# A change to a kernel

A Trainium2 kernel in raw Bass. Each change is traced through the code before it is run; then its result is given, and at the end why.

## The inputs

From the reference program:

~~~python
D_MODEL = 1024
BATCH = 1
SEQ = 256
DEPTH = 2
CHUNK = 64
N_MIXERS = 2
N_LAYERS_A = (DEPTH + 1) // 2
N_LAYERS_B = DEPTH // 2
SGU_BLOCK = 128
SGU_WIDTH = 2 * D_MODEL
SGU_GROUPS = 16
SGU_GROUP_DIM = SGU_WIDTH // SGU_GROUPS
RWKV_HEAD_DIM = 64
RWKV_HEADS = D_MODEL // RWKV_HEAD_DIM
DECAY_LORA = 64
AAA_LORA = 64
MV_LORA = 32
GATE_LORA = 128
FFN_HIDDEN = 4 * D_MODEL
RMS_EPS = 1e-6
LN_EPS = 1e-5
GN_EPS = 64e-5
DEPTH_2 = 1
ATTN_HEADS = 8
HEAD_DIM = 64
ATTN_WIDTH = ATTN_HEADS * HEAD_DIM
Q_BLOCK = 128
POOL_WINDOWS = (2, 4, 8, 16)
POOL_GROUPS = len(POOL_WINDOWS)
POOL_WIDTH = D_MODEL - ATTN_WIDTH
POOL_GROUP_DIM = POOL_WIDTH // POOL_GROUPS
IN_WIDTH = 3 * ATTN_WIDTH + ATTN_HEADS + POOL_WIDTH
N_EXPERT_GROUPS = 4
EXPERTS_PER_GROUP = 8
TOP_K_EXPERT = 2
D_EXPERT = 256
N_MOD = 6
EPS = 1e-6
NEG_INF = -1e30
FGATE_BIAS_INIT = 3.0
_drawn_inputs = setup_inputs
def setup_inputs(seed=0):
    out = dict(first_inputs(seed))
    for name, value in second_inputs(seed + 1).items():
        if name != "x":
            out[name + "_2"] = value
    return out
def setup_inputs(seed=0):
    import zlib
    import numpy as np
    out = dict(_drawn_inputs(seed))
    spreads = {}
    factors = {'sgu_b_in': 4.034,
     'sgu_ln_g': 3.485,
     'sgu_ln_b': 6.029,
     'rwkv_w_lora_a': 8.0,
     'rwkv_w_lora_b': 8.0,
     'rwkv_a0': 3.892,
     'rwkv_k_k': 4.035,
     'rwkv_k_a': 3.482,
     'rwkv_ln_g': 4.721,
     'rwkv_ln_b': 7.67,
     'norm_mix_g_2': 8.0,
     'norm_ffn_g_2': 4.723,
     'norm_final_g_2': 8.534,
     'b_fgate_2': 37.508,
     'pool_scale_2': 2.828,
     'b_router_group_2': 8.0,
     'b_router_expert_2': 8.0}
    for name, (base, spread) in spreads.items():
        noise = np.random.default_rng([zlib.crc32(name.encode()), seed]).standard_normal(out[name].shape)
        drawn = base * np.exp(spread * noise) if base else spread * noise
        out[name] = __import__('jax').numpy.asarray(drawn.astype(out[name].dtype))
    for name, factor in factors.items():
        out[name] = (out[name] * factor).astype(out[name].dtype)
    return out
~~~

## The kernel

This version passes the check below. Parts that the changes do not touch are left out, as marked.

~~~python
from contextlib import ExitStack
import numpy as np
import concourse.bass as bass
from concourse import mybir
F32 = mybir.dt.float32
F32R = mybir.dt.float32r
ALU = mybir.AluOpType
ACT = mybir.ActivationFunctionType
AX = mybir.AxisListType
P = 128
SEQ, D = 256, 1024
TT = SEQ // P
KT = D // P
# ... lines 14 to 16 left out
HEADS, HD = 16, 64
CH = 64
NCH = SEQ // CH
AH = 8
AW = AH * HD
PG = 4
# ... lines 23 to 35 left out
AHEAD = 3
SLOT = 2048
STAGES = [("sgu_v", 8), ("sgu_u", 8), ("sgu_out", 8), ("ffn0", 32), ("rwkv_k", 4), ("rwkv_r", 4),
          ("rwkv_v", 4), ("rwkv_o", 4), ("ffn1", 32), ("in2", 8), ("out2", 4)]
FIRST, PIECES = {}, 0
for _name, _count in STAGES:
    FIRST[_name] = PIECES
# ... lines 43 to 53 left out
CST, NCST = {}, 0
for _name, _count in CONSTS:
    CST[_name] = NCST
# ... lines 57 to 77 left out
    half = np.arange(P)[:, None] // HD
# ... lines 79 to 84 left out
def pool_matrices():
    out = np.zeros((PG, SEQ, SEQ), np.float32)
# ... lines 87 to 91 left out
    return np.ascontiguousarray(out.reshape(PG, TT, P, SEQ).transpose(2, 1, 0, 3))
def attention_constants():
    t, s = np.arange(P)[:, None], np.arange(P)[None, :]
    diag = np.where(s <= t, 0.0, NEG)
# ... lines 96 to 108 stand in the diff
          "rwkv_g_lora_a", "rwkv_g_lora_b", "final_norm_g", "norm_final_g_2",
          "b_ada_2"]
def build(nc, a, out):
    with ExitStack() as ctx:
        sems = {}
        def sem(name):
            if name not in sems:
                sems[name] = ctx.enter_context(nc.semaphore(name))
            return sems[name]
# ... lines 118 to 127 left out
        X = sb("X", TT * D)
        arena_at = where[0]
        arena = sb("arena", 11 * SLOT + SLOT // 2)
        cst = sb("cst", NCST)
# ... lines 132 to 136 left out
        zeros, zero_cols = zeros_bf[:, :], zeros_bf[:, 0:1].to_broadcast([P, 512])
        assert where[0] <= nc.sbuf_usable_end, where[0]
        Xv = X[:, :].rearrange("p (t d) -> p t d", t=TT)
        def slot(i, n=1):
            return arena[:, i * SLOT:(i + n) * SLOT]
        def slot_r(name, i, cols, skip=0):
            return sb(name, cols, F32R, at=arena_at + 4 * (i * SLOT + skip))
        def tiles(ap, k=KT):
            return ap.rearrange("p (k t) -> p k t", k=k)
# ... lines 146 to 148 left out
        def colv(name, j):
            return col[:, COL[name] + j:COL[name] + j + 1]
        ident = cc("ident")
# ... lines 152 to 161 left out
        gst = small[:, 128:224]
# ... lines 163 to 166 left out
        HhT, HlT = tiles(Hh[:, :]), tiles(Hl[:, :])
# ... lines 168 to 196 left out
        MASKED = {"Arb": (r_Arb, "incl_upper", 8), "Aak": (r_Aak, "strict_upper", 16), "Ark": (r_Ark, "incl_upper", 16)}
        MATRIX_STEPS = [("M", 0, 0), ("B", 0, 2), ("M", 1, 6), ("B", 1, 0), ("K", 0, 4), ("K", 1, 0)]
# ... lines 199 to 202 left out
        NR = NG + EXPERTS
        W_SMALL = KT * AH + KT * NR + PG * P
        B_SMALL = AH + NR
        s_w = slot(1)[:, 0:W_SMALL]
        s_b = slot(1)[:, W_SMALL:W_SMALL + B_SMALL]
# ... lines 208 to 210 left out
        w_pool = s_w[:, KT * (AH + NR):].rearrange("p (g n) -> p g n", g=PG)
        causal = s_c[:, 0:3 * P]
        cum = s_c[:, 3 * P:3 * P + TT * SEQ].rearrange("p (t n) -> p t n", t=TT)
        f_cols = s_c[:, 3 * P + TT * SEQ:]
# ... lines 215 to 219 left out
        finrow_first, finrow = arena[:, 11 * SLOT:11 * SLOT + D], slot(10)[:, 0:D]
        scaled_x = tiles(slot(9), TT)
        rstd_first = scr[:, 80:82]
        ss_first, std_first, eps_first = scr[:, 82:84], scr[:, 84:86], scr[:, 86:88]
# ... lines 224 to 239 stand in the diff
        iota = small[:, 384:640]
        slots12 = scr[:, 0:4].rearrange("p (w t) -> p w t", w=2)
        wslot = scr[:, 128:132].rearrange("p (b n) -> p b n", b=2)
        G12 = slot(8)[:, 0:4 * QUAD].rearrange("p (w t n) -> p w t n", w=2, t=TT)
        Gw = [slot(8)[:, (4 + 2 * b) * QUAD:(6 + 2 * b) * QUAD] for b in range(2)]
        token_weight = [arena[:, 11 * SLOT + 204 + 2 * w:11 * SLOT + 206 + 2 * w] for w in range(2)]
        Grs = [slot_r(f"Gr{b}", 9, TT * QUAD, TT * QUAD * b) for b in range(2)]
        GrT = [tiles(g[:, :], TT) for g in Grs]
        scatter = [slot_r(f"scatter{b}", 9, TT * QUAD, TT * QUAD * (b + 2)) for b in range(2)]
        picked = [tiles(slot(4 + b)) for b in range(2)]
# ... lines 250 to 264 left out
        C2h, C2l = slot_r("C2h", 8, SLOT), slot_r("C2l", 9, SLOT)
        C2hT, C2lT = tiles(C2h[:, :]), tiles(C2l[:, :])
        ro = arena[:, 11 * SLOT:11 * SLOT + D]
        ps = ctx.enter_context(nc.psum_tensor("ps", [P, 8, 512], F32))
# ... lines 269 to 277 left out
        hi_done, lo_done, used = sem("hi_done"), sem("lo_done"), sem("pieces_done")
# ... lines 279 to 300 left out
        def _(sp):
            def load(n, src, i=None, k=KT, per=0):
                if i is not None:
                    sp.wait_ge(lo_done, i * per + (n - RING + 1))
                elif n >= RING:
                    sp.wait_ge(*low_of(n - RING))
                sp.dma_start(piece(raw, n, k), src).then_inc(raw_in[n % RING], 16)
            sp.dma_start(Xv[:, 0, :], a["x"][0][0:P, :]).then_inc(sem("x_in0"), 16)
            sp.dma_start(ident, a["consts"][:, CST["ident"]:CST["ident"] + P]).then_inc(sem("ident_in"), 16)
# ... lines 310 to 364 left out
                ada_loads(1, i)
            w = krows(a["w_in_2"][0])
            for c in range(8):
# ... lines 368 to 378 stand in the diff
            def pair_loads(v, b, gate_up_free, down_free):
                sp.wait_ge(sem("gate_up_mm"), gate_up_free)
                for j in range(2):
                    for s_ in range(2):
                        expert_part(j, b + s_, v[s_])
                sp.wait_ge(sem("down_mm"), down_free)
                for s_ in range(2):
                    expert_part(2, b + s_, v[s_])
            for b in range(4):
                for j in range(3):
# ... lines 389 to 391 left out
                    else:
                        sp.wait_ge(used, PIECES - RING + n % RING + 1)
# ... lines 394 to 411 left out
        def _(pool):
            def lo(n, i=None):
                pool.wait_ge(hi_done, n + 1 if i is None else i * RING + (n + 1))
                pool.tensor_tensor(wlo[n % RING][:, :], raw[n % RING][:, :],
                                   whi[n % RING][:, :].bitcast(F32), ALU.subtract).then_inc(lo_done, 1)
# ... lines 417 to 422 left out
            pool.wait_ge(used, FIRST["rwkv_o"])
            for ap, odd in ((r_X, 1), (r_Y, 0)):
                pool.tensor_copy(ap.rearrange("p t h (s two) -> p (t h) s two", two=2)[:, :, :, odd],
                                 cc("ident64").rearrange("p (s two) -> p s two", two=2)[:, :, odd].unsqueeze(1
                                 ).to_broadcast([P, TT * HEADS, CH // 2])).then_inc(sem("Q_zero"), 1)
            for lv in range(1, 5):
                pool.memset(r_Q[lv].rearrange("p t h s -> p (t h s)"), 0.0).then_inc(sem("Q_zero"), 1)
            for name in ("Arb", "Aak", "Ark"):
                dst, mask, copied = MASKED[name]
# ... lines 432 to 445 left out
        def _(act):
            def hi(n, i=0, per=0):
                if isinstance(i, int):
                    n += per * i
                    if n >= PIECES:
                        return
                    act.wait_ge(raw_in[n % RING], 16 * (n // RING + 1))
                    if n >= RING:
                        act.wait_ge(used, n - RING + 1)
                else:
                    act.wait_ge(raw_in[n % RING], i * (16 * per // RING) + 16 * (n // RING + 1))
                    act.wait_ge(used, i * per + (n - RING + 1))
                act.activation(whi[n % RING][:, :], raw[n % RING][:, :], ACT.Copy).then_inc(hi_done, 1)
# ... lines 459 to 462 left out
                        act.wait_ge(sem("zeros"), 1)
# ... lines 464 to 480 left out
            act.wait_ge(sem("zeros"), 1)
# ... lines 482 to 553 left out
            def rwkv():
# ... lines 555 to 617 left out
                for q in range(4):
                    act.activation(r_ktm[:, q // 2, by_heads(q), :], turned(4 + q).rearrange("p (h s) -> p h s", h=8),
                                   ACT.Copy).then_inc(sem("turned"), 1)
                for q in range(4):
                    act.activation(r_AU[:, q // 2, by_heads(q), 0, :], turned(8 + q).rearrange("p (h s) -> p h s", h=8),
                                   ACT.Copy).then_inc(sem("turned"), 1)
# ... lines 624 to 626 left out
                for q in range(4):
                    src = turned(16 + q).rearrange("p (f n) -> p f n", f=2)
# ... lines 629 to 631 left out
                for q in range(4):
                    act.activation(r_AU[:, q // 2, by_heads(q), 1, :], turned(20 + q).rearrange("p (h s) -> p h s", h=8),
                                   ACT.Copy).then_inc(sem("turned"), 1)
# ... lines 635 to 642 left out
                for b in range(4):
# ... lines 644 to 646 left out
                    act.activation(gst[:, 32 + 8 * b:40 + 8 * b], gst[:, 64 + 8 * b:72 + 8 * b], ACT.Sqrt, bias=gn_eps,
                                   scale=1.0 / HD).then_inc(sem("gn_std"), 1)
# ... lines 649 to 655 left out
            def gates_and_mixer():
# ... lines 657 to 661 left out
                for t in range(TT):
                    act.wait_ge(x_part, 4 * 3 + 2 * t + 2)
                    act.activation(tiles(slot(4), 2)[:, t, :], Xv[:, t, :], ACT.Square, scale=D ** -0.5,
                                   accum_out=ss_first[:, t:t + 1]).then_inc(sem("norm_ss"), 1)
# ... lines 666 to 668 left out
                for t in range(TT):
                    act.wait_ge(sem("scaled_x"), t + 1)
                    act.activation(tiles(slot(4), 2)[:, t, :], scaled_x[:, t, :], ACT.Square, scale=D ** -0.5,
                                   accum_out=ss[:, t:t + 1]).then_inc(sem("norm_ss"), 1)
                    act.wait_ge(sem("norm_ss"), TT * nth(4) + t - 1)
                    act.wait_ge(sem("eps_first"), t + 1)
                    act.activation(std[:, t:t + 1], ss[:, t:t + 1], ACT.Sqrt, bias=eps_first[:, t:t + 1]
                                   ).then_inc(sem("norm_std"), 1)
                act.wait_ge(sem("modcol"), 2)
# ... lines 678 to 709 stand in the diff
                gains(5, r_h, lambda j: gain2[:, 8 + j:9 + j], lambda j: modcol[:, 24 + j:25 + j])
                act.wait_ge(sem("norm_xn"), TT * 6)
                for t in range(TT):
                    act.activation(tiles(XhT[:, t, :]), by_rows(t), ACT.Copy, scale=rstd[:, t:t + 1]
                                   ).then_inc(sem("x_hi"), 1)
                act.dma_start(finrow, a["norm_final_g_2"].unsqueeze(0).to_broadcast([P, D])
                              ).then_inc(sem("fin_in"), 16)
                act.wait_ge(sem("ro_logits"), 1)
                act.activation(ro[:, 72:80], ro[:, 72:80], ACT.Exp).then_inc(sem("ro_exp"), 1)
                act.wait_ge(sem("ro_logits"), 2)
                act.activation(ro[:, 200:202], ro[:, 200:202], ACT.Exp).then_inc(sem("ro_exp"), 1)
# ... lines 721 to 729 left out
                def two_quads(i):
                    for q in range(2):
                        for pr in range(2):
# ... lines 733 to 740 left out
                            for half in range(2):
                                ins = act.activation(Yh[:, 512 * half:512 * (half + 1)], ps[:, 4 + half, :], ACT.Copy,
                                                     scale=wslot[:, q, pr:pr + 1])
# ... lines 744 to 759 left out
        def _(dve):
            chained = [0]
            chain = sem("dve_chain")
            def do(ins):
                chained[0] += 1
                ins.then_inc(chain, 1)
            def settle():
                dve.wait_ge(chain, chained[0])
# ... lines 768 to 789 left out
            dve.memset(zeros, 0.0).then_inc(sem("zeros"), 1)
# ... lines 791 to 933 left out
            def rwkv():
# ... lines 935 to 1021 left out
                            do(dve.tensor_tensor(r_M[:, t, g::2, :], src[g], wide(cc("strict_lower")), ALU.mult))
# ... lines 1023 to 1116 left out
                for b in range(4):
                    group = slice(8 * b, 8 * (b + 1))
                    dve.wait_ge(sem("y_sq"), b + 1)
                    dve.tensor_reduce(var[:, group], eight(r_sq, b), AX.X, ALU.add).then_inc(sem("gn_var"), 1)
# ... lines 1121 to 1125 left out
                def gated(q):
# ... lines 1127 to 1132 left out
                    dve.tensor_tensor(src, src, r_gT[:, 2 * q:2 * q + 2, :], ALU.mult).then_inc(sem("y_gated"), 1)
                def low(q):
                    dve.wait_ge(sem("y_hi"), q + 1)
                    dve.tensor_tensor(ClT[:, 2 * q:2 * q + 2, :], ps[:, 4 + q, :].rearrange("p (f n) -> p f n", f=2),
                                      ChT[:, 2 * q:2 * q + 2, :].bitcast(F32), ALU.subtract).then_inc(sem("rwkv_T"), 1)
# ... lines 1138 to 1160 left out
            def gated_add(m, done, before, last):
                tmp = tiles(slot(7 if m else 4), 4)
                for b in range(4):
                    if m == 0 and b < 3:
                        dve.wait_ge(acc_done, before + b + 1)
                    else:
                        dve.wait_ge(done, last if m == 0 else b + 1)
# ... lines 1168 to 1171 left out
            def mixer2():
# ... lines 1173 to 1180 left out
                do(dve.reciprocal(rstd_first, std_first))
                modulation(1)
                scales(4)
                for j in range(KT):
# ... lines 1185 to 1187 left out
                    settle()
                    dve.tensor_tensor(HlT[:, j, :], r_h[:, j, :], HhT[:, j, :].bitcast(F32), ALU.subtract
                                      ).then_inc(sem("norm_h"), 1)
# ... lines 1191 to 1272 stand in the diff
                scales(5)
                logits = ro[:, 0:72].rearrange("p (t n) -> p t n", t=TT)
                lg, le = logits[:, :, 0:NG], logits[:, :, NG:].rearrange("p t (g e) -> p t g e", g=NG)
# ... lines 1276 to 1300 left out
                dve.tensor_tensor(gexp, lg, spread(gmax, NG), ALU.subtract).then_inc(sem("ro_logits"), 1)
# ... lines 1302 to 1312 left out
                dve.tensor_tensor(e2, m2, m1, ALU.subtract).then_inc(sem("ro_logits"), 1)
# ... lines 1314 to 1451 left out
            def transposed_split(name, dh, dl):
                for q in range(4):
                    dve.wait_ge(sem(f"{name}_tp"), q + 1)
                    both = slice(2 * q, 2 * q + 2)
                    src = ps[:, 4 + q, :].rearrange("p (f t) -> p f t", f=2)
                    do(dve.tensor_copy(dh[:, both, :], src))
                    settle()
                    dve.tensor_tensor(dl[:, both, :], src, dh[:, both, :].bitcast(F32),
                                      ALU.subtract).then_inc(sem(f"{name}_T"), 1)
# ... lines 1461 to 1466 left out
        def _(pe):
# ... lines 1468 to 1471 left out
            def have(n, i=None, per=0):
                if i is None:
                    pe.wait_ge(*low_of(n))
                else:
                    pe.wait_ge(lo_done, i * per + (n + 1))
                return n
            def feature_tiles(n, bank, xh, xl, wait_k=None):
                wh, wl = piece(whi, n, KT), piece(wlo, n, KT)
                for f in range(2):
                    for k in range(KT):
                        if wait_k and f == 0:
                            wait_k(k)
                        c = slice(P * f, P * (f + 1))
# ... lines 1485 to 1493 stand in the diff
                        c = slice(P * t, P * (t + 1))
# ... lines 1495 to 1503 stand in the diff
                            w = slice(512 * half, 512 * (half + 1))
                            ins = mm3(ps[:, 2 * t + half, :], xh[:, k, c], xl[:, k, c], wh[:, k, w], wl[:, k, w],
                                      first and k == 0, last and k == 1)
                        if 2 * t + half == 3:
                            ins.then_inc(used, 1)
                        elif mark:
                            ins.then_inc(acc_done, 1)
# ... lines 1511 to 1523 left out
            pe.wait_ge(sem("zeros"), 1)
            h_ready = norm(0)
            for c in range(8):
# ... lines 1527 to 1529 left out
                token_tiles(n, 2 * (c // 2 % 2), HhT, HlT, c % 2, h_ready if c < 2 else None).then_inc(used, 1)
            for c in range(8):
# ... lines 1532 to 1534 left out
                feature_tiles(n, 4 + c % 4, HhT, HlT).then_inc(used, 1)
# ... lines 1536 to 1887 left out
            def mixer2():
# ... lines 1889 to 1897 left out
                h_ready = norm(4)
                def f_gate():
                    pe.wait_ge(sem("small_in"), 48)
                    pe.wait_ge(sem("gates_done"), 1)
                    for t in range(TT):
                        for k in range(KT):
# ... lines 1904 to 1982 stand in the diff
                for t in range(TT):
                    for k in range(KT):
# ... lines 1985 to 1989 left out
                for t in range(TT):
                    for s_ in range(TT):
# ... lines 1992 to 2013 left out
                def scatter_add(buf, pair, finish=False):
                    for t in range(TT):
                        w = scatter[buf][:, SEQ * pair + P * t:SEQ * pair + P * (t + 1)]
                        for half in range(2):
                            h = slice(512 * half, 512 * (half + 1))
                            pe.matmul(ps[:, 2 * t + half, :], w, Yh[:, h], start=False, stop=False,
                                      skip_group_check=True)
                            pe.matmul(ps[:, 2 * t + half, :], w, Yl[:, h], start=False, stop=False,
                                      skip_group_check=True)
                            if finish:
                                pe.matmul(ps[:, 2 * t + half, :], zeros, zero_cols, start=False, stop=True,
                                          skip_group_check=True).then_inc(sem("moe_done"), 1)
# ... lines 2026 to 2092 left out
    def columns(v):
        return np.asarray(v, np.float32).reshape(-1, P).T
# ... lines 2095 to 2130 left out
~~~

## The check

Each version is built for the chip and then run in the instruction-level simulator with its race detector on. The run must end, and the outputs must be finite and agree with the reference within bounds. A version can fail by a data race, a semaphore race, a deadlock, NaN or inf, wrong values, a read of memory that it has not written, or a refusal by the build. The simulator fills memory that was never written with NaN and refuses most reads of bytes that still belong to an earlier tile.

## Change 1, to the kernel above

~~~diff
--- before.py
+++ after.py
@@ -96,13 +96,17 @@
     mask = np.concatenate([diag, np.zeros((P, P)), diag], 1)
     cum = (np.arange(SEQ)[:, None] <= np.arange(SEQ)[None, :]) * 1.0
     cum = cum.reshape(TT, P, SEQ).transpose(1, 0, 2).reshape(P, TT * SEQ)
-    rows = np.zeros((P, 2 + AH))
-    rows[AH:2 * AH, 0] = 1.0
-    rows[0:AH, 1] = 1.0
-    for h in range(AH):
-        rows[h, 2 + h] = rows[AH + h, 2 + h] = 1.0
+    rows = np.zeros((P, 2 + AH // 2))
+    for odd in range(2):
+        base = HD * odd
+        rows[base + AH:base + 2 * AH, 0] = 1.0
+        rows[base:base + AH, 1] = 1.0
+        for j in range(AH // 2):
+            h = 2 * j + odd
+            rows[base + h, 2 + j] = rows[base + AH + h, 2 + j] = 1.0
     return np.concatenate([mask, cum, rows], 1).astype(np.float32)
-ATTC = 3 * P + TT * SEQ + 2 + AH
+ATTC = 3 * P + TT * SEQ + 2 + AH // 2
+FR = HD + 2 * AH
 DIRECT = ["x", "ffn_w1", "ffn_w2", "sgu_w_in", "sgu_b_in", "sgu_b_s", "sgu_w_out", "rwkv_w_rkv",
           "rwkv_w_o", "w_ada_2", "w_in_2", "w_out_2", "w_expert_gate_2", "w_expert_up_2",
           "w_expert_down_2", "rwkv_w_lora_a", "rwkv_w_lora_b", "rwkv_a_lora_a", "rwkv_a_lora_b",
@@ -224,16 +228,23 @@
         qT, kT = tiles(slot(5)[:, 0:1024], 4), tiles(slot(5)[:, 1024:2048], 4)
         vtm, utm = tiles(slot(6)[:, 0:1024], TT), tiles(slot(6)[:, 1024:2048], TT)
         poolm = slot(7).rearrange("p (t g n) -> p t g n", t=TT, g=PG)
-        lf2 = arena[:, 11 * SLOT:11 * SLOT + 64].rearrange("p (t n) -> p t n", t=TT)
-        f_tmp = arena[:, 11 * SLOT + 64:11 * SLOT + 128]
-        f_a = arena[0:2 * AH, 11 * SLOT + 128:11 * SLOT + 384]
-        f_b = arena[0:2 * AH, 11 * SLOT + 384:11 * SLOT + 640]
-        f_bh = tiles(slot(4), AH)[0:2 * AH]
-        prob = slot(2)[:, 0:6 * P].rearrange("p (b n) -> p b n", b=2)
-        probT = slot(3)[:, 0:6 * P].rearrange("p (b n) -> p b n", b=2)
-        pdiff = slot(2)[:, 1024:1536].rearrange("p (b n) -> p b n", b=2)
-        pmix = slot(3)[:, 1024:1536].rearrange("p (b n) -> p b n", b=2)
-        att_stat = gst[:, 0:8].rearrange("p (b n) -> p b n", b=2)
+        f_at = 11 * SLOT
+        lf2 = arena[:, f_at:f_at + TT * 2 * FR].rearrange("p (t n) -> p t n", t=TT)
+        f_tmp = arena[:, f_at + 320:f_at + 336]
+        f_a = arena[0:FR, f_at + 384:f_at + 640]
+        f_b = arena[0:FR, f_at + 640:f_at + 896]
+        f_bh = tiles(slot(4)[:, 0:4 * SEQ], 4)[0:FR]
+        prob_at = CST["strict_lower"]
+        def prob(h):
+            if h // 2 % 2 == 0:
+                return slot(8)[:, 384 * (h % 2):384 * (h % 2 + 1)]
+            return cst[:, prob_at + 384 * (h % 2):prob_at + 384 * (h % 2 + 1)]
+        def probT(h):
+            place, n = (slot(0), h) if h < 5 else (slot(9), h - 5) if h < 7 else (slot(4)[:, 1024:SLOT], 0)
+            return place[:, 384 * n:384 * (n + 1)]
+        pdiff = slot(4)[:, 1408:1920].rearrange("p (b n) -> p b n", b=2)
+        att_max, att_sum = gst[:, 0:2 * AH], gst[:, 2 * AH:4 * AH].rearrange("p (t h) -> p t h", t=TT)
+        att_out = tiles(slot(5)[:, 0:1024], TT)
         moe_index = nc.alloc_sbuf_tensor_at("moe_index", [P, EXTRA + 1], mybir.dt.int32, offset=where[0])
         where[0] += 64
         assert where[0] <= nc.sbuf_usable_end, where[0]
@@ -368,11 +379,12 @@
                 if c < 4:
                     load(FIRST["in2"] + c, w[:, :, 256 * c:256 * (c + 1)])
                 else:
-                    at = 512 * (c // 2) + (AH if c >= 6 else 0)
+                    at = 3 * 512 + AH if c < 6 else 2 * 512
                     load(FIRST["in2"] + c, w[:, 4 * (c % 2):4 * (c % 2) + 4, at:at + 512], k=4)
             w = krows(a["w_out_2"][0])
             for c in range(4):
-                load(FIRST["out2"] + c, w[:, 2 * c:2 * c + 2, :], k=2)
+                k = (2 * c + KT // 2) % KT
+                load(FIRST["out2"] + c, w[:, k:k + 2, :], k=2)
             def expert_part(j, b, v):
                 sp.dma_start(w_e[b][j][:, :].rearrange("p (o n) -> p o n", o=1), w_expert[j][:, bass.ds(v, 1), :]
                              ).then_inc(sem(f"w_in{b // 2}{j}"), 16)
@@ -678,32 +690,55 @@
                 gains(4, HhT, lambda j: gain2[:, j:j + 1], lambda j: modcol[:, j:j + 1])
                 act.wait_ge(sem("gate_mm"), 9)
                 act.dma_start(slot(7), a["pool_matrices"]).then_inc(sem("pool_in"), 16)
-                for c in range(8):
-                    act.wait_ge(used, FIRST["in2"] + c + 1)
-                    if c < 4:
-                        act.activation((qT if c < 2 else kT)[:, 2 * (c % 2):2 * (c % 2) + 2, :],
-                                       ps[:, 4 + c, :].rearrange("p (f n) -> p f n", f=2), ACT.Copy,
-                                       scale=HD ** -0.5 if c < 2 else 1.0).then_inc(sem("in2_copied"), 1)
-                    elif c % 2:
-                        for t in range(TT):
-                            act.activation((vtm if c < 6 else utm)[:, t, :], ps[:, c - 1 + t, :], ACT.Copy
-                                           ).then_inc(sem("in2_copied"), 1)
-                    hi(FIRST["in2"] + c + AHEAD)
-                    if c == 3:
-                        fl = f_tmp[:, 16:32].rearrange("p (t n) -> p t n", t=TT)
+                IN, OUT = FIRST["in2"], FIRST["out2"]
+                fl = f_tmp.rearrange("p (t n) -> p t n", t=TT)
+                for c in range(4):
+                    act.wait_ge(used, IN + c + 1)
+                    act.activation((qT if c < 2 else kT)[:, 2 * (c % 2):2 * (c % 2) + 2, :],
+                                   ps[:, 4 + c, :].rearrange("p (f n) -> p f n", f=2), ACT.Copy,
+                                   scale=HD ** -0.5 if c < 2 else 1.0).then_inc(sem("in2_copied"), 1)
+                    hi(IN + c + AHEAD)
+                    if c == 0:
                         act.wait_ge(sem("f_negabs"), 1)
                         act.activation(fl, fl, ACT.Exp).then_inc(sem("f_ln"), 1)
                         act.wait_ge(sem("f_ln"), 1)
                         act.activation(fl, fl, ACT.Ln, bias=1.0).then_inc(sem("f_ln"), 1)
-                for h in range(AH):
-                    st = att_stat[:, h % 2, :]
-                    act.wait_ge(sem("att_max"), h + 1)
-                    p_ = prob[:, h % 2, :]
-                    act.activation(p_[:, 0:P], p_[:, 0:P], ACT.Exp, bias=st[:, 0:1], accum_out=st[:, 2:3])
-                    act.activation(p_[:, P:3 * P], p_[:, P:3 * P], ACT.Exp, bias=st[:, 1:2],
-                                   accum_out=st[:, 3:4]).then_inc(sem("att_exp"), 1)
-                for c in range(4):
-                    hi(FIRST["out2"] + c + AHEAD)
+                def exponentials(p):
+                    for h in (2 * p, 2 * p + 1):
+                        act.wait_ge(sem("att_max"), h + 1)
+                        for t, at in ((0, slice(0, P)), (1, slice(P, 3 * P))):
+                            ins = act.activation(prob(h)[:, at], ps[:, 2 * (p % 2) + h % 2, at], ACT.Exp,
+                                                 bias=att_max[:, 2 * h + t:2 * h + t + 1],
+                                                 accum_out=att_sum[:, t, h:h + 1])
+                        ins.then_inc(sem("att_exp"), 1)
+                def token_copies(dst, first):
+                    for t in range(TT):
+                        act.activation(dst[:, t, :], ps[:, first + t, :], ACT.Copy).then_inc(sem("in2_copied"), 1)
+                def pool_high(g):
+                    act.wait_ge(sem("pmix_mm"), g + 1)
+                    act.activation(C2hT[:, 4 + g, :], ps[:, 6 + g % 2, SEQ:2 * SEQ], ACT.Copy, scale=colv("pool_scale", g)
+                                   ).then_inc(sem("c2_hi"), 1)
+                exponentials(0)
+                hi(IN + 7)
+                exponentials(1)
+                act.wait_ge(used, IN + 6)
+                token_copies(utm, 6)
+                exponentials(2)
+                hi(OUT)
+                exponentials(3)
+                hi(OUT + 1)
+                pool_high(0)
+                pool_high(1)
+                act.wait_ge(used, IN + 8)
+                token_copies(vtm, 4)
+                pool_high(2)
+                pool_high(3)
+                hi(OUT + 2)
+                hi(OUT + 3)
+                for j in range(4):
+                    act.wait_ge(sem("att_tp"), j // 2 + 1)
+                    act.activation(C2hT[:, j, :], ps[:, 6 + j // 2, SEQ * (j % 2):SEQ * (j % 2 + 1)], ACT.Copy
+                                   ).then_inc(sem("c2_hi"), 1)
             def moe():
                 act.dma_start(iota, a["iota"]).then_inc(sem("iota_in"), 16)
                 squares(5, 5)
@@ -1191,82 +1226,93 @@
                 gate_rows()
                 for t in range(TT):
                     do(dve.tensor_scalar(Xv[:, t, :], scaled_x[:, t, :], rstd_first[:, t:t + 1], None, ALU.mult))
-                z = f_tmp[:, 0:16].rearrange("p (t n) -> p t n", t=TT)
-                e = f_tmp[:, 16:32].rearrange("p (t n) -> p t n", t=TT)
+                z = ps[:, 3, 0:16].rearrange("p (t n) -> p t n", t=TT)
+                e = f_tmp.rearrange("p (t n) -> p t n", t=TT)
                 dve.wait_ge(sem("small_in"), 48)
+                do(dve.memset(lf2, 0.0))
                 dve.wait_ge(sem("f_mm"), 1)
-                do(dve.memset(lf2, 0.0))
-                do(dve.tensor_tensor(z, ps[:, 3, 0:16].rearrange("p (t n) -> p t n", t=TT),
-                                     s_b[:, 0:AH].unsqueeze(1).to_broadcast([P, TT, AH]), ALU.add))
+                do(dve.tensor_tensor(z, z, s_b[:, 0:AH].unsqueeze(1).to_broadcast([P, TT, AH]), ALU.add))
                 settle()
                 do(dve.tensor_scalar(e, z, -1.0, None, ALU.mult))
                 settle()
-                dve.tensor_tensor(e, e, z, ALU.min).then_inc(sem("f_negabs"), 1)
+                dve.tensor_tensor(e, z, e, ALU.min).then_inc(sem("f_negabs"), 1)
+                dve.wait_ge(sem("f_negabs"), 1)
                 do(dve.tensor_scalar(z, z, 0.0, None, ALU.min))
                 settle()
                 dve.wait_ge(sem("f_ln"), 2)
-                do(dve.tensor_tensor(lf2[:, :, 0:AH], z, e, ALU.subtract))
-                dve.tensor_tensor(lf2[:, :, 24:32], e, z, ALU.subtract).then_inc(sem("f_log"), 1)
+                for odd in range(2):
+                    at = HD * odd
+                    do(dve.tensor_tensor(lf2[:, :, at:at + AH], z, e, ALU.subtract))
+                    at = FR + HD * odd + AH
+                    ins = dve.scalar_tensor_tensor(lf2[:, :, at:at + AH], z, -1.0, e, ALU.mult, ALU.add)
+                    if odd == 0:
+                        do(ins)
+                settle()
+                ins.then_inc(sem("f_log"), 1)
                 dve.wait_ge(sem("F_mm"), 1)
-                do(dve.tensor_scalar(f_a, ps[0:16, 3, 0:SEQ], f_cols[0:16, 0:1], None, ALU.add))
-                do(dve.tensor_scalar(f_b, ps[0:16, 2, 0:SEQ], f_cols[0:16, 1:2], None, ALU.add))
-                settle()
-                for h in range(AH):
-                    ins = dve.tensor_scalar(f_bh[:, h, :], f_b, f_cols[0:16, 2 + h:3 + h], None, ALU.mult)
+                do(dve.tensor_scalar(f_a, ps[0:FR, 3, 0:SEQ], f_cols[0:FR, 0:1], None, ALU.add))
+                do(dve.tensor_scalar(f_b, ps[0:FR, 2, 0:SEQ], f_cols[0:FR, 1:2], None, ALU.add))
+                settle()
+                for j in range(AH // 2):
+                    ins = dve.tensor_scalar(f_bh[:, j, :], f_b, f_cols[0:FR, 2 + j:3 + j], None, ALU.mult)
                 ins.then_inc(sem("f_log"), 1)
-                for g in range(PG):
+                def maxima(p):
+                    for h in (2 * p, 2 * p + 1):
+                        score = ps[:, 2 * (p % 2) + h % 2, 0:3 * P]
+                        dve.wait_ge(sem("score_mm"), p + 1)
+                        do(dve.tensor_tensor(score, score, causal, ALU.add))
+                        settle()
+                        do(dve.tensor_reduce(att_max[:, 2 * h:2 * h + 1], score[:, 0:P], AX.X, ALU.max, negate=True))
+                        settle()
+                        dve.tensor_reduce(att_max[:, 2 * h + 1:2 * h + 2], score[:, P:3 * P], AX.X, ALU.max, negate=True
+                                          ).then_inc(sem("att_max"), 1)
+                def transposed(p):
+                    dve.wait_ge(sem("probT_mm"), p + 1)
+                    for h in (2 * p, 2 * p + 1):
+                        ins = dve.tensor_copy(probT(h), ps[:, 2 * (p % 2) + h % 2, 0:3 * P])
+                        if h % 2 == 0:
+                            do(ins)
+                    ins.then_inc(sem("probT"), 1)
+                def difference(g):
                     dve.wait_ge(sem("pool_mm"), g + 1)
                     if g >= 2:
                         dve.wait_ge(sem("pmix_mm"), g - 1)
-                    dve.tensor_copy(pdiff[:, g % 2, :], ps[:, 4 + g % 2, 0:SEQ]).then_inc(sem("pdiff"), 1)
-                    dve.wait_ge(sem("pmix_mm"), g + 1)
-                    do(dve.tensor_scalar(pmix[:, g % 2, :], ps[:, 6 + g % 2, 0:SEQ], colv("pool_scale", g), None,
-                                         ALU.mult))
-                    settle()
-                    do(dve.tensor_copy(C2hT[:, 4 + g, :], pmix[:, g % 2, :]))
-                    settle()
-                    dve.tensor_tensor(C2lT[:, 4 + g, :], pmix[:, g % 2, :], C2hT[:, 4 + g, :].bitcast(F32),
-                                      ALU.subtract).then_inc(sem("pool_done"), 1)
-                def softmax_in(h):
-                    p_, st = prob[:, h % 2, :], att_stat[:, h % 2, :]
-                    dve.wait_ge(sem("score_mm"), h + 1)
-                    if h >= 2:
-                        dve.wait_ge(sem("probT_mm"), h - 1)
-                    do(dve.tensor_tensor(p_, ps[:, h % 2, 0:3 * P], causal, ALU.add))
-                    settle()
-                    do(dve.tensor_tensor(p_, ps[:, 2 + h % 2, 0:3 * P], p_, ALU.add))
-                    settle()
-                    do(dve.tensor_reduce(st[:, 0:1], p_[:, 0:P], AX.X, ALU.max, negate=True))
-                    dve.tensor_reduce(st[:, 1:2], p_[:, P:3 * P], AX.X, ALU.max, negate=True
-                                      ).then_inc(sem("att_max"), 1)
-                def softmax_scale(h):
-                    p_, st = prob[:, h % 2, :], att_stat[:, h % 2, :]
-                    dve.wait_ge(sem("att_exp"), h + 1)
-                    do(dve.reciprocal(st[:, 2:4], st[:, 2:4]))
-                    settle()
-                    do(dve.tensor_scalar(p_[:, 0:P], p_[:, 0:P], st[:, 2:3], None, ALU.mult))
-                    dve.tensor_scalar(p_[:, P:3 * P], p_[:, P:3 * P], st[:, 3:4], None, ALU.mult
-                                      ).then_inc(sem("prob"), 1)
-                def softmax_out(h):
-                    dve.wait_ge(sem("probT_mm"), h + 1)
-                    if h >= 2:
-                        dve.wait_ge(sem("av_mm"), h - 1)
-                    dve.tensor_copy(probT[:, h % 2, :], ps[:, 4 + h % 2, 0:3 * P]).then_inc(sem("probT"), 1)
-                    if h % 2:
-                        dve.wait_ge(sem("av_mm"), h + 1)
-                        j = h // 2
-                        src = ps[:, 6 + j % 2, 0:SEQ]
-                        do(dve.tensor_copy(C2hT[:, j, :], src))
-                        settle()
-                        dve.tensor_tensor(C2lT[:, j, :], src, C2hT[:, j, :].bitcast(F32),
-                                          ALU.subtract).then_inc(sem("att_done"), 1)
-                dve.wait_ge(sem("pool_done"), PG)
-                softmax_in(0)
-                for h in range(AH):
-                    softmax_scale(h)
-                    if h + 1 < AH:
-                        softmax_in(h + 1)
-                    softmax_out(h)
+                    dve.tensor_copy(pdiff[:, g % 2, :], ps[:, 6 + g % 2, 0:SEQ]).then_inc(sem("pdiff"), 1)
+                def pool_low(g):
+                    dve.wait_ge(sem("c2_hi"), g + 1)
+                    dve.scalar_tensor_tensor(C2lT[:, 4 + g, :], ps[:, 6 + g % 2, SEQ:2 * SEQ], colv("pool_scale", g),
+                                             C2hT[:, 4 + g, :].bitcast(F32), ALU.mult, ALU.subtract
+                                             ).then_inc(sem("c2_lo"), 1)
+                settle()
+                maxima(0)
+                maxima(1)
+                transposed(0)
+                maxima(2)
+                transposed(1)
+                maxima(3)
+                transposed(2)
+                difference(0)
+                difference(1)
+                transposed(3)
+                pool_low(0)
+                pool_low(1)
+                difference(2)
+                difference(3)
+                pool_low(2)
+                pool_low(3)
+                dve.wait_ge(sem("att_exp"), AH)
+                do(dve.reciprocal(att_sum, att_sum))
+                settle()
+                for t in range(TT):
+                    dve.wait_ge(sem("av_mm"), t + 1)
+                    dve.tensor_tensor(att_out[:, t, :].rearrange("p (h s) -> p h s", h=AH),
+                                      ps[:, 4 + t, :].rearrange("p (h s) -> p h s", h=AH),
+                                      att_sum[:, t, :].unsqueeze(2).to_broadcast([P, AH, HD]), ALU.mult
+                                      ).then_inc(sem("att_scaled"), 1)
+                for j in range(4):
+                    dve.wait_ge(sem("c2_hi"), 4 + j + 1)
+                    dve.tensor_tensor(C2lT[:, j, :], ps[:, 6 + j // 2, SEQ * (j % 2):SEQ * (j % 2 + 1)],
+                                      C2hT[:, j, :].bitcast(F32), ALU.subtract).then_inc(sem("c2_lo"), 1)
                 settle()
                 gated_add(0, used, ACC_BEFORE["out2"], PIECES)
             def moe():
@@ -1485,9 +1531,9 @@
                         ins = mm3(ps[:, bank, 256 * f:256 * (f + 1)], wh[:, k, c], wl[:, k, c],
                                   xh[:, k, :], xl[:, k, :], k == 0, k == KT - 1)
                 return ins
-            def token_tiles(n, bank, xh, xl, half, wait_k=None):
+            def token_tiles(n, bank, xh, xl, half, wait_k=None, ts=range(TT)):
                 wh, wl = piece(whi, n, 4), piece(wlo, n, 4)
-                for t in range(TT):
+                for t in ts:
                     for k in range(4):
                         if wait_k and t == 0:
                             wait_k(4 * half + k)
@@ -1495,9 +1541,9 @@
                         ins = mm3(ps[:, bank + t, :], xh[:, 4 * half + k, c], xl[:, 4 * half + k, c],
                                   wh[:, k, :], wl[:, k, :], half == 0 and k == 0, half == 1 and k == 3)
                 return ins
-            def accumulate(n, xh, xl, first, last, mark=False):
+            def accumulate(n, xh, xl, first, last, mark=False, ts=range(TT)):
                 wh, wl = piece(whi, n, 2), piece(wlo, n, 2)
-                for t in range(TT):
+                for t in ts:
                     for half in range(2):
                         for k in range(2):
                             c = slice(P * t, P * (t + 1))
@@ -1904,79 +1950,122 @@
                             ins = pe.matmul(ps[:, 3, AH * t:AH * (t + 1)], r_h[:, k, P * t:P * (t + 1)], w_f[:, k, :],
                                             start=k == 0, stop=k == KT - 1)
                     ins.then_inc(sem("f_mm"), 1)
-                for c in range(8):
-                    n = have(FIRST["in2"] + c)
-                    if c < 4:
-                        feature_tiles(n, 4 + c, HhT, HlT, h_ready if c == 0 else None).then_inc(used, 1)
-                    else:
-                        pe.wait_ge(sem("in2_copied"), 2 * (c // 2) - 2)
-                        token_tiles(n, 4 + 2 * (c // 2 % 2), HhT, HlT, c % 2).then_inc(used, 1)
-                    if c == 0:
-                        f_gate()
-                    if c == 5:
-                        pe.wait_ge(sem("f_log"), 1)
-                        for b, at in ((3, 0), (2, 16)):
-                            for t in range(TT):
-                                ins = pe.matmul(ps[0:16, b, 0:SEQ], lf2[:, t, at:at + 16], cum[:, t, :],
-                                                start=t == 0, stop=t == TT - 1)
-                        ins.then_inc(sem("F_mm"), 1)
-                pe.wait_ge(sem("in2_copied"), 8)
-                pe.wait_ge(sem("pool_in"), 16)
+                def scores(p):
+                    if p >= 2:
+                        pe.wait_ge(sem("probT"), p - 1)
+                    pe.wait_ge(sem("in2_copied"), 3 if p < 2 else 4)
+                    blocks = ((slice(0, P), 0, P), (slice(P, 3 * P), 1, SEQ))
+                    for o, t, s_ in blocks:
+                        tok = slice(P * t, P * (t + 1))
+                        for odd in range(2):
+                            f = slice(HD * odd, HD * (odd + 1))
+                            pe.matmul(ps[:, 2 * (p % 2) + odd, o], qT[f, p, tok], kT[f, p, 0:s_], start=o.start == 0,
+                                      stop=False, skip_group_check=True)
+                    for o, t, s_ in blocks:
+                        tok = slice(P * t, P * (t + 1))
+                        for odd in range(2):
+                            f = slice(HD * odd, HD * odd + 2 * AH)
+                            ins = pe.matmul(ps[:, 2 * (p % 2) + odd, o], f_a[f, tok], f_bh[f, p, 0:s_], start=False,
+                                            stop=True, skip_group_check=True)
+                    ins.then_inc(sem("score_mm"), 1)
+                def prob_transposes(p):
+                    pe.wait_ge(sem("att_exp"), 2 * p + 2)
+                    for h in (2 * p, 2 * p + 1):
+                        for b in range(3):
+                            ins = pe.transpose(ps[:, 2 * (p % 2) + h % 2, P * b:P * (b + 1)], prob(h)[:, P * b:P * (b + 1)],
+                                               ident)
+                    ins.then_inc(sem("probT_mm"), 1)
                 def pool_mean(g):
+                    if g >= 2:
+                        pe.wait_ge(sem("c2_lo"), g - 1)
                     for t in range(TT):
-                        ins = pe.matmul(ps[:, 4 + g % 2, 0:SEQ], utm[:, t, P * g:P * (g + 1)], poolm[:, t, g, :],
+                        ins = pe.matmul(ps[:, 6 + g % 2, 0:SEQ], utm[:, t, P * g:P * (g + 1)], poolm[:, t, g, :],
                                         start=t == 0, stop=t == TT - 1)
                     ins.then_inc(sem("pool_mm"), 1)
                 def pool_mix(g):
                     pe.wait_ge(sem("pdiff"), g + 1)
-                    pe.matmul(ps[:, 6 + g % 2, 0:SEQ], w_pool[:, g, :], pdiff[:, g % 2, :],
+                    pe.matmul(ps[:, 6 + g % 2, SEQ:2 * SEQ], w_pool[:, g, :], pdiff[:, g % 2, :],
                               start=True, stop=True).then_inc(sem("pmix_mm"), 1)
+                def weighted_values():
+                    pe.wait_ge(sem("in2_copied"), 8)
+                    pe.wait_ge(sem("probT"), 4)
+                    for t in range(TT):
+                        for h in range(AH):
+                            o = ps[:, 4 + t, HD * h:HD * (h + 1)]
+                            for b in range(t + 1):
+                                ins = pe.matmul(o, probT(h)[:, P * (t + b):P * (t + b + 1)], vtm[:, b, HD * h:HD * (h + 1)],
+                                                start=b == 0, stop=b == t)
+                        ins.then_inc(sem("av_mm"), 1)
+                def out_transposes():
+                    for t in range(TT):
+                        pe.wait_ge(sem("att_scaled"), t + 1)
+                        if t == 0:
+                            pe.wait_ge(sem("c2_lo"), 4)
+                        for j in range(4):
+                            ins = pe.transpose(ps[:, 6 + j // 2, SEQ * (j % 2) + P * t:SEQ * (j % 2) + P * (t + 1)],
+                                               att_out[:, t, P * j:P * (j + 1)], ident)
+                            if t == TT - 1 and j % 2:
+                                ins.then_inc(sem("att_tp"), 1)
+                for c in range(4):
+                    n = have(FIRST["in2"] + c)
+                    feature_tiles(n, 4 + c, HhT, HlT, h_ready if c == 0 else None).then_inc(used, 1)
+                    if c == 0:
+                        f_gate()
+                    if c == 2:
+                        pe.wait_ge(sem("f_log"), 1)
+                        for b, at in ((3, 0), (2, FR)):
+                            for t in range(TT):
+                                ins = pe.matmul(ps[0:FR, b, 0:SEQ], lf2[:, t, at:at + FR], cum[:, t, :],
+                                                start=t == 0, stop=t == TT - 1)
+                        ins.then_inc(sem("F_mm"), 1)
+                def columns(c, t):
+                    n = have(FIRST["in2"] + c)
+                    ins = token_tiles(n, 6 if c < 6 else 4, HhT, HlT, c % 2, None, (t,))
+                    if t == 1:
+                        ins.then_inc(used, 1)
+                pe.wait_ge(sem("f_log"), 2)
+                scores(0)
+                pe.wait_ge(sem("in2_copied"), 4)
+                columns(4, 0)
+                scores(1)
+                columns(4, 1)
+                prob_transposes(0)
+                columns(5, 0)
+                scores(2)
+                columns(5, 1)
+                prob_transposes(1)
+                columns(6, 0)
+                scores(3)
+                columns(6, 1)
+                prob_transposes(2)
+                pe.wait_ge(sem("in2_copied"), 6)
+                pe.wait_ge(sem("pool_in"), 16)
                 pool_mean(0)
                 pool_mean(1)
-                for g in range(PG):
-                    if g >= 2:
-                        pe.wait_ge(sem("pool_done"), g - 1)
-                    pool_mix(g)
-                    if g + 2 < PG:
-                        pool_mean(g + 2)
-                pe.wait_ge(sem("f_log"), 2)
-                def scores(h):
-                    f, j = slice(HD * (h % 2), HD * (h % 2 + 1)), h // 2
-                    if h >= 2:
-                        pe.wait_ge(sem("att_max"), h - 1)
-                    for o, t, s_ in ((slice(0, P), 0, P), (slice(P, 3 * P), 1, SEQ)):
-                        tok = slice(P * t, P * (t + 1))
-                        pe.matmul(ps[:, h % 2, o], qT[f, j, tok], kT[f, j, 0:s_], start=True, stop=True)
-                    for o, t, s_ in ((slice(0, P), 0, P), (slice(P, 3 * P), 1, SEQ)):
-                        tok = slice(P * t, P * (t + 1))
-                        ins = pe.matmul(ps[:, 2 + h % 2, o], f_a[:, tok], f_bh[:, h, 0:s_], start=True, stop=True)
-                    ins.then_inc(sem("score_mm"), 1)
-                pe.wait_ge(sem("pool_done"), PG)
-                scores(0)
-                scores(1)
-                for h in range(AH):
-                    pe.wait_ge(sem("prob"), h + 1)
-                    if h >= 2:
-                        pe.wait_ge(sem("probT"), h - 1)
-                    for b in range(3):
-                        ins = pe.transpose(ps[:, 4 + h % 2, P * b:P * (b + 1)], prob[:, h % 2, P * b:P * (b + 1)], ident)
-                    ins.then_inc(sem("probT_mm"), 1)
-                    if h + 2 < AH:
-                        scores(h + 2)
-                    pe.wait_ge(sem("probT"), h + 1)
-                    j, f = h // 2, slice(HD * (h % 2), HD * (h % 2 + 1))
-                    if j >= 2:
-                        pe.wait_ge(sem("att_done"), j - 1)
-                    V = [vtm[:, t, HD * h:HD * (h + 1)] for t in range(TT)]
-                    o, pT = ps[f, 6 + j % 2, 0:SEQ], probT[:, h % 2, :]
-                    pe.matmul(o[:, 0:P], V[0], pT[:, 0:P], start=True, stop=True)
-                    pe.matmul(o[:, P:SEQ], V[0], pT[:, P:2 * P], start=True, stop=False)
-                    pe.matmul(o[:, P:SEQ], V[1], pT[:, 2 * P:3 * P], start=False, stop=True).then_inc(sem("av_mm"), 1)
-                for c in range(4):
+                columns(7, 0)
+                prob_transposes(3)
+                pool_mix(0)
+                pool_mix(1)
+                columns(7, 1)
+                pool_mean(2)
+                pool_mean(3)
+                pe.wait_ge(sem("probT"), 4)
+                def project(c, ts=range(TT)):
                     n = have(FIRST["out2"] + c)
-                    if c < 2:
-                        pe.wait_ge(sem("att_done"), 4)
-                    accumulate(n, C2hT[:, 2 * c:2 * c + 2, :], C2lT[:, 2 * c:2 * c + 2, :], c == 0, c == 3, c == 3)
+                    k = (2 * c + KT // 2) % KT
+                    if c != 1 or 0 in ts:
+                        pe.wait_ge(sem("c2_lo"), (2, 4, 6, 8)[c])
+                    accumulate(n, C2hT[:, k:k + 2, :], C2lT[:, k:k + 2, :], c == 0, c == 3, c == 3, ts)
+                project(0, (0,))
+                pool_mix(2)
+                pool_mix(3)
+                project(0, (1,))
+                weighted_values()
+                project(1, (0,))
+                out_transposes()
+                project(1, (1,))
+                project(2)
+                project(3)
             def moe():
                 norm(5)
                 pe.wait_ge(sem("norm_hi"), 4 * 6)
~~~

### Trace

1. Hunks in order.
- Constants: `rows` becomes [128, 2+4], with two copies based at partitions 0 and 64. FR = 64+16 = 80.
- Buffers: `lf2` takes 320 columns, `f_tmp` 320:336, `f_a` 384:640, `f_b` 640:896. `f_bh` is slot 4 0:1024. `prob` is slot 8 0:768 or 768 columns of `cst`. `probT` is in slots 0, 9 and 4. `pdiff` is slot 4 1408:1920. `att_out` is over `qT`.
- Sync loads: the u columns go to pieces 4-5 and v to 6-7. The out2 rows rotate by four.
- ACT: copies, exponentials, `pool_high`, high halves; semaphores `in2_copied`, `att_exp`, `c2_hi`.
- DVE: gate in PSUM, `maxima`, `transposed`, `difference`, `pool_low`, output scaling; semaphores `att_max`, `probT`, `pdiff`, `c2_lo`, `att_scaled`.
- PE: `ts` in `token_tiles` and `accumulate`; a new interleaved schedule over banks 0-7.

2. Spaces and shapes. `f_b` ends at 11*SLOT+896, inside the extra 1024 columns. `probT(4)` ends at 1920 and `probT(6)` at 768 of slot 9. `probT(7)` is slot 4 1024:1408, and `pdiff` starts at 1408. `f_bh` is 4*256 = 1024. No overlap here.

3. Gate arithmetic. `z` is bank 3, columns 0:16. Is there an instruction with two PSUM inputs? Each has at most z as a PSUM input, so none does. After `min(z,0)`, the first copy is z-e = log sigmoid and the second is -z+e. For head h = 2j+odd, row base+h of `f_a` is F and of `f_bh` is 1; row base+8+h is 1 and -F. The sum F[t]-F[s] is right. Rows 16:64 are zero through the memset.

4. Does `f_log` 1 cover all four lf2 writes? `settle()` stands after the last instruction, yet the increment sits on that instruction. The odd-0 writes and the odd-1 first write precede it on the in-order DVE queue, and the DVE pipe drains between such operations. The increment marks the last write, so the matmul at c == 2 sees all of them. The rewrite of z waits for `f_negabs` 1, closing its write-after-read.

5. Score groups. For p=0, even writes bank 0 and odd bank 1. Block 0:128 has start=True and clears the bank's bits. Block 128:384 has start=False and finds bits clear, so it overwrites. The `f_a` products then add. Row groups 0 and 64 go to different banks, so no two row tiles meet in one bank. The f slices 0:16 and 64:80 lie within FR.

6. First trip. `scores(0)` waits `f_log` 2 and `in2_copied` 3; q pair 0 and k pair 0 come from copies c=0 and c=2. Earlier DVE reads of banks 0-3 precede `f_log` 2. `columns(4, 0)` on bank 6 waits `in2_copied` 4, when the copies out of 6 and 7 are done. `scores(1)` uses banks 2 and 3, which `f_a` and `f_b` have already left.

7. Middle trip. `prob_transposes(0)` waits `att_exp` 2, so ACT has left banks 0-1. `transposed(0)` needs `probT_mm` 1, and `scores(2)` waits `probT` 1. `scores(3)` waits `probT` 2, which needs `att_exp` 4; that is `exponentials(1)`, ahead of ACT's wait for used IN+6. `prob` for p=2 reuses slot 8 after att_max from `score_mm` 3, which PE issued after `probT` 1. No cycle.

8. Weight ring. `hi(IN + 7)` follows `exponentials(0)`; the piece is needed only at `columns(7, 0)`. `hi(OUT)` follows exponentials(2) and `hi(OUT + 1)` exponentials(3), neither needing out2. `hi(OUT + 3)` could at most need used OUT+1 with a ring of three; that comes from `project(0, (1,))`, needing `pdiff` 4, which DVE gives without ACT's later work. Pieces OUT..OUT+3 are each converted once.

9. Pool branch. Bank 6+g%2 holds the mean in 0:256 and the mix in 256:512. `pool_mix(0)` waits `pdiff` 1, so DVE has left the bank. ACT reads after `pmix_mm` 1, DVE after `c2_hi` 1. `pool_mean(2)` waits `c2_lo` 1. `pool_high(0)` and `(1)` precede ACT's wait for used IN+8, while `columns(7, 1)` needs neither. `difference(2)` also has `pmix_mm` 1 for the pdiff reuse. This closes.

10. Values. `weighted_values` waits `in2_copied` 8 and `probT` 4; banks 4-5 were left by `token_copies(vtm, 4)`. For t=1, blocks 1 and 2 of probT match v tiles 0 and 1. Each head group closes before the next start=True clears bits. `att_sum` is inverted after `att_exp` 8. `att_out` overwrites `qT` after all scores.

11. Projection. k = 4, 6, 0, 2 matches the load order; waits are `c2_lo` 2, 4, 6, 8. Banks 0-1 are free at probT 3 and banks 2-3 at probT 4. Each piece increments `used` once, at t=1. C2h columns 0:1024 overwrite `prob` only after `att_tp`; C2l columns 0:1024 overwrite probT(5), (6) after the values are made.

12. Final split. ACT for j=0 reads bank 6 0:256, then goes on to j=1, bank 6 256:512. DVE for j=0 waits `c2_hi` 5 and reads bank 6 0:256. So ACT j=1 and DVE j=0 read one bank together, unordered. The Trainium skill's PSUM page says such read pairs on one bank and quadrant collide on silicon. No bytes are written by either, so it is not a data race in the ordinary sense; whether the simulator counts read against read is not shown. This stays open.

13. Unseen reuse. Slot 0 and the 768 columns from `CST["strict_lower"]` depend on left-out lines: the order of CONSTS, the place of `s_c`, and any later mask reader. No printed line contradicts them; `ident` could be hit only by an order that is not shown.

14. Weighing. Values, waits and ring order close on the printed lines. The riskiest new access is the shared read of bank 6 in step 12; the writes around it are closed by `att_tp` and by `c2_lo` 4 before the transposes. No line orders the two reads, so a bank-conflict report is the main alternative, followed by the unseen `cst` reuse. The forecast is a pass, with moderate confidence.

Verdict before the run: it passes the check (chance of passing: 66 in 100).

### Result

The version failed with a data race.

~~~text
PsumBankConflict: PSUM bank conflict (core 0): DVE READ(ps) and the earlier Activation READ(ps) both use PSUM bank 6, partitions 0-31, and nothing orders them: the earlier instruction is Activation instruction #424 and engine DVE is only synchronized with Activation instructions through #423.
Prior Instruction I-1496 : ACT Activation wait:S[att_tp]>=1 out=[dt.float32r@C2h_102_set+256:[[2048, 128], [1, 256]]] in=[dt.float32@ps_set+3328:[[4096, 128], [1, 256]], 0, 1, 0] func=ActivationFunctionType.Copy  update:S[c2_hi]++1
Current Instruction I-2763 : DVE TensorTensor wait:S[c2_hi]>=5 out=[dt.float32r@C2l_103_set:[[2048, 128], [1, 256]]] in=[dt.float32@ps_set+3072:[[4096, 128], [1, 256]], dt.float32@C2h_102_set:[[2048, 128], [1, 256]]] op=AluOpType.subtract  update:S[c2_lo]++1
~~~

## Trying a fix

Step 12 found this: #424 is ACT's `j = 1` copy (`ps_set+3328`), unordered with DVE's `j = 0` subtraction (`ps_set+3072`), which waits only for `c2_hi` 5. DVE must wait until ACT leaves each bank: 6, then 8, also curing bank 7's `j = 2, 3` pair.

~~~diff
--- before.py
+++ after.py
@@ -1311,5 +1311,5 @@
                                       ).then_inc(sem("att_scaled"), 1)
                 for j in range(4):
-                    dve.wait_ge(sem("c2_hi"), 4 + j + 1)
+                    dve.wait_ge(sem("c2_hi"), 4 + 2 * (j // 2 + 1))
                     dve.tensor_tensor(C2lT[:, j, :], ps[:, 6 + j // 2, SEQ * (j % 2):SEQ * (j % 2 + 1)],
                                       C2hT[:, j, :].bitcast(F32), ALU.subtract).then_inc(sem("c2_lo"), 1)
~~~

DVE reads bank 6 after `c2_hi` 6 and bank 7 after 8, when both ACT copies of that bank are done. ACT needs only `att_tp` 1 and 2, which PE gives without a later `c2_lo`, so no cycle forms, and the `c2_lo` counts stay 2, 4, 6, 8. The main remaining risk is a later reader of the overwritten `cst` columns in the left-out expert code, or a wrong value. A pass is more likely than not. Chance of passing: 77 in 100.

The patched version passed the check.

The pass confirms that `c2_hi` 6 and 8 close both pairs and that the check finds no second fault behind them; it shows nothing of a chip, where the patched version was not run. The patch cures the fault. It gives up only the overlap of the first subtraction on a bank with ACT's second copy from it. Waits 6 and 8 for tiles 1 and 3 are unchanged. The forecast's risk in left-out expert code was a guess.

## Why change 1 failed

The rule, from the message and the Trainium skill's PSUM page, is that two engines may not use one bank and quadrant unordered, reads against reads included. In the kernel before the change, DVE did both the copy and the subtraction.

A chip would be exposed too: that page measured overlapping ScalarE and VectorE reads raising `PSUM_COLLISION`, mostly with wrong data. This kernel was not run on one.

The trace in hindsight. Step 12 found the exact pair, then set it aside: "No bytes are written by either, so it is not a data race in the ordinary sense". It left open whether read against read counts, and step 14 forecast a pass over it. The check fails a version for a data race, and this run reports the bank conflict as one; the PSUM page that step 12 cited includes reads against reads. Step 12 also did not carry the same test to bank 7.

Step 4 reached its order by a sound ground, the in-order DVE queue with the increment on the last write, but added a false one, "the DVE pipe drains between such operations". The Trainium skill's VectorE page says this drain is not a data-visibility fence. `settle()` stands after the last write, so it does not hold that write back, and PE sees only the `f_log` increment on it. The patched version keeps those lines; its pass settles nothing about the chip.

To carry over. When a split moves its high-half copy to ACT and leaves the subtraction on DVE, list every ACT access to the PSUM bank and quadrants that DVE reads, and check that a semaphore orders each one either before or after that DVE read; disjoint columns and read-only access do not make the pair safe.
